# Start-up of the first layer: split input loads, early first projection tiles, and renumbered PSUM tiles for the first norm

A Trainium2 kernel in raw Bass, reviewed for correctness before it was run.

## The reference

~~~python
import functools
import jax
import jax.numpy as jnp
from jax import lax
import numpy as np
D_MODEL = 1024
BATCH = 1
SEQ = 512
DEPTH = 2
DEC_BATCH = 8
DEC_SEQ = 4
PAST_LEN = 2048
PAGE_SIZE = 128
N_AB = (DEPTH + 1) // 2
N_C = DEPTH // 2
CONV_W = D_MODEL // 2
CONV_K = 3
N_HEADS = 8
NOPE_DIM = 64
ROPE_DIM = 32
V_DIM = 64
KV_RANK = 256
Q_RANK = 384
ROPE_THETA = 10000.0
ATTN_SCALE = (NOPE_DIM + ROPE_DIM) ** -0.5
Q_BLOCK = 128
MIX_WIDTH_AB = CONV_W + N_HEADS * V_DIM
IN_AB = 3 * CONV_W + Q_RANK + KV_RANK + ROPE_DIM
CHUNK = 128
GMLP_WIDTH = D_MODEL
GMLP_GROUPS = 8
GMLP_GROUP_W = GMLP_WIDTH // GMLP_GROUPS
D_FF = 4 * D_MODEL
PLE_DIM = 256
EPS = 1e-6
kernel_name = 'hybrid_conv_mla_gmlp_decoder_step'
def _rms(x, g):
    xf = x.astype(jnp.float32)
    y = xf * lax.rsqrt(jnp.mean(xf * xf, axis=-1, keepdims=True) + EPS)
    return (y * g.astype(jnp.float32)).astype(x.dtype)
def _split_last(z, sizes):
    parts, off = [], 0
    for s in sizes:
        parts.append(z[..., off:off + s])
        off += s
    return parts
def _rope_tables(pos):
    inv = ROPE_THETA ** (-jnp.arange(0, ROPE_DIM, 2, dtype=jnp.float32) / ROPE_DIM)
    ang = pos.astype(jnp.float32)[:, None] * inv[None, :]
    return jnp.cos(ang), jnp.sin(ang)
def _rope(x, cos, sin):
    half = ROPE_DIM // 2
    shape = (1, cos.shape[0]) + (1,) * (x.ndim - 3) + (half,)
    c = cos.reshape(shape)
    s = sin.reshape(shape)
    xf = x.astype(jnp.float32)
    x1, x2 = xf[..., :half], xf[..., half:]
    return jnp.concatenate([x1 * c - x2 * s, x2 * c + x1 * s], axis=-1).astype(x.dtype)
def _mla_attend_causal(q_lat, q_pe, ckv, kpe):
    b, t, h, r = q_lat.shape
    n_blk = t // Q_BLOCK
    qb = q_lat.reshape(b, n_blk, Q_BLOCK, h, r).transpose(1, 0, 2, 3, 4)
    pb = q_pe.reshape(b, n_blk, Q_BLOCK, h, ROPE_DIM).transpose(1, 0, 2, 3, 4)
    kpos = jnp.arange(t)
    def block(args):
        ql, qp, i = args
        s = jnp.einsum('bqhr,bkr->bhqk', ql, ckv) + jnp.einsum('bqhp,bkp->bhqk', qp, kpe)
        qpos = i * Q_BLOCK + jnp.arange(Q_BLOCK)
        s = jnp.where(kpos[None, :] <= qpos[:, None], s.astype(jnp.float32) * ATTN_SCALE, -jnp.inf)
        pr = jax.nn.softmax(s, axis=-1).astype(ckv.dtype)
        return jnp.einsum('bhqk,bkr->bqhr', pr, ckv)
    o = lax.map(block, (qb, pb, jnp.arange(n_blk)))
    return o.transpose(1, 0, 2, 3, 4).reshape(b, t, h, r)
def _mla_attend_paged(q_lat, q_pe, ckv, kpe, pool_ckv, pool_kpe, page_table):
    b, t, h, r = q_lat.shape
    past_c = pool_ckv[page_table]
    past_p = pool_kpe[page_table]
    n_pages, page = past_c.shape[1], past_c.shape[2]
    n_past = n_pages * page
    s_past = (jnp.einsum('bthr,bnsr->bhtns', q_lat, past_c)
              + jnp.einsum('bthp,bnsp->bhtns', q_pe, past_p)).reshape(b, h, t, n_past)
    s_new = jnp.einsum('bthr,bkr->bhtk', q_lat, ckv) + jnp.einsum('bthp,bkp->bhtk', q_pe, kpe)
    causal = jnp.tril(jnp.ones((t, t), dtype=bool))
    s_new = jnp.where(causal, s_new.astype(jnp.float32) * ATTN_SCALE, -jnp.inf)
    s = jnp.concatenate([s_past.astype(jnp.float32) * ATTN_SCALE, s_new], axis=-1)
    pr = jax.nn.softmax(s, axis=-1).astype(ckv.dtype)
    pr_past = pr[..., :n_past].reshape(b, h, t, n_pages, page)
    return (jnp.einsum('bhtns,bnsr->bthr', pr_past, past_c)
            + jnp.einsum('bhtk,bkr->bthr', pr[..., n_past:], ckv))
def _conv_mla_mixer(a, conv_prev, cos, sin, w_in, conv_w, q_norm, w_uq, kv_norm, w_uk, w_uv, w_out, attend):
    b, t, _ = a.shape
    hc, gc, gb, cq, ckv, kpe = _split_last(a @ w_in, (CONV_W, CONV_W, CONV_W, Q_RANK, KV_RANK, ROPE_DIM))
    up = jnp.concatenate([conv_prev, gc * hc], axis=1)
    conv = conv_w[0] * up[:, 0:t]
    for k in range(1, CONV_K):
        conv = conv + conv_w[k] * up[:, k:k + t]
    y_conv = gb * conv
    conv_state = up[:, t:]
    ckv = _rms(ckv, kv_norm)
    kpe = _rope(kpe, cos, sin)
    q = (_rms(cq, q_norm) @ w_uq).reshape(b, t, N_HEADS, NOPE_DIM + ROPE_DIM)
    q_nope = q[..., :NOPE_DIM]
    q_pe = _rope(q[..., NOPE_DIM:], cos, sin)
    q_lat = jnp.einsum('bthn,rhn->bthr', q_nope, w_uk)
    o_lat = attend(q_lat, q_pe, ckv, kpe)
    y_att = jnp.einsum('bthr,rhv->bthv', o_lat, w_uv).reshape(b, t, N_HEADS * V_DIM)
    y = jnp.concatenate([y_conv, y_att], axis=-1) @ w_out
    return y, conv_state, ckv, kpe
def _chunk_gmlp_mixer(a, w_in, v_norm, w_s, b_s, w_out):
    b, t, _ = a.shape
    z = jax.nn.gelu(a @ w_in, approximate=False)
    u = z[..., :GMLP_WIDTH]
    v = _rms(z[..., GMLP_WIDTH:], v_norm)
    n_chunks = -(-t // CHUNK)
    vp = jnp.pad(v, ((0, 0), (0, n_chunks * CHUNK - t), (0, 0)))
    vp = vp.reshape(b, n_chunks, CHUNK, GMLP_GROUPS, GMLP_GROUP_W)
    ws = jnp.where(jnp.tril(jnp.ones((CHUNK, CHUNK), dtype=bool)), w_s, jnp.zeros_like(w_s))
    s = jnp.einsum('gts,bcsgd->bctgd', ws, vp) + b_s.T[None, None, :, :, None]
    s = s.reshape(b, n_chunks * CHUNK, GMLP_WIDTH)[:, :t]
    return (u * s) @ w_out, v
def _sqrelu_mlp(a, w1, w2):
    hid = jnp.maximum(a @ w1, 0)
    return (hid * hid) @ w2
def _trunk(x, p, pos0, conv_prev, attend_fns, prm):
    b, t, _ = x.shape
    cos, sin = _rope_tables(pos0 + jnp.arange(t, dtype=jnp.int32))
    h = x
    conv_out, ckv_out, kpe_out, v_out = [], [], [], []
    for i in range(DEPTH):
        j = i // 2
        a = _rms(h, prm['norm_mix'][i])
        if i % 2 == 0:
            y, cs, ckv, kpe = _conv_mla_mixer(
                a, conv_prev[j], cos, sin, prm['w_in_ab'][j], prm['conv_w'][j], prm['q_norm'][j],
                prm['w_uq'][j], prm['kv_norm'][j], prm['w_uk'][j], prm['w_uv'][j], prm['w_out_ab'][j],
                attend_fns[j])
            conv_out.append(cs)
            ckv_out.append(ckv)
            kpe_out.append(kpe)
        else:
            y, v = _chunk_gmlp_mixer(a, prm['w_in_c'][j], prm['v_norm'][j], prm['w_s'][j],
                                     prm['b_s'][j], prm['w_out_c'][j])
            v_out.append(v)
        h = h + y
        h = h + _sqrelu_mlp(_rms(h, prm['norm_ffn'][i]), prm['w_ff1'][i], prm['w_ff2'][i])
        gate = jax.nn.sigmoid(_rms(h, prm['norm_ple'][i]) @ prm['w_ple_gate'][i])
        h = h + gate * (p[i] @ prm['w_ple'][i])
    return _rms(h, prm['norm_f']), conv_out, ckv_out, kpe_out, v_out
def setup_inputs(seed: int = 0) -> dict:
    key = jax.random.key(seed)
    k = jax.random.split(key, 29)
    f32 = jnp.float32
    def nrm(kk, shape, scale):
        return jax.random.normal(kk, shape, f32) * scale
    def gain(kk, shape):
        return 1.0 + 0.05 * jax.random.normal(kk, shape, f32)
    n_pages = PAST_LEN // PAGE_SIZE
    n_used = DEC_BATCH * n_pages
    n_pool = n_used + n_used // 4
    page_table = jax.random.permutation(k[5], n_pool)[:n_used].reshape(DEC_BATCH, n_pages).astype(jnp.int32)
    return {
        'x_prompt': nrm(k[0], (BATCH, SEQ, D_MODEL), 1.0),
        'x_sample': nrm(k[1], (DEC_BATCH, DEC_SEQ, D_MODEL), 1.0),
        'cache_ckv': nrm(k[2], (N_AB, n_pool, PAGE_SIZE, KV_RANK), 1.0),
        'cache_kpe': nrm(k[3], (N_AB, n_pool, PAGE_SIZE, ROPE_DIM), 1.0),
        'state_conv': nrm(k[4], (N_AB, DEC_BATCH, CONV_K - 1, CONV_W), 1.0),
        'page_table': page_table,
        'p_prompt': nrm(k[6], (DEPTH, BATCH, SEQ, PLE_DIM), 1.0),
        'p_sample': nrm(k[7], (DEPTH, DEC_BATCH, DEC_SEQ, PLE_DIM), 1.0),
        'norm_mix': gain(k[8], (DEPTH, D_MODEL)),
        'w_in_ab': nrm(k[9], (N_AB, D_MODEL, IN_AB), D_MODEL ** -0.5),
        'conv_w': nrm(k[10], (N_AB, CONV_K, CONV_W), CONV_K ** -0.5),
        'q_norm': gain(k[11], (N_AB, Q_RANK)),
        'w_uq': nrm(k[12], (N_AB, Q_RANK, N_HEADS * (NOPE_DIM + ROPE_DIM)), Q_RANK ** -0.5),
        'kv_norm': gain(k[13], (N_AB, KV_RANK)),
        'w_uk': nrm(k[14], (N_AB, KV_RANK, N_HEADS, NOPE_DIM), KV_RANK ** -0.5),
        'w_uv': nrm(k[15], (N_AB, KV_RANK, N_HEADS, V_DIM), KV_RANK ** -0.5),
        'w_out_ab': nrm(k[16], (N_AB, MIX_WIDTH_AB, D_MODEL), MIX_WIDTH_AB ** -0.5),
        'w_in_c': nrm(k[17], (N_C, D_MODEL, 2 * GMLP_WIDTH), D_MODEL ** -0.5),
        'v_norm': gain(k[18], (N_C, GMLP_WIDTH)),
        'w_s': nrm(k[19], (N_C, GMLP_GROUPS, CHUNK, CHUNK), CHUNK ** -0.5),
        'b_s': 1.0 + 0.02 * jax.random.normal(k[20], (N_C, GMLP_GROUPS, CHUNK), f32),
        'w_out_c': nrm(k[21], (N_C, GMLP_WIDTH, D_MODEL), GMLP_WIDTH ** -0.5),
        'norm_ffn': gain(k[22], (DEPTH, D_MODEL)),
        'w_ff1': nrm(k[23], (DEPTH, D_MODEL, D_FF), D_MODEL ** -0.5),
        'w_ff2': nrm(k[24], (DEPTH, D_FF, D_MODEL), D_FF ** -0.5),
        'norm_ple': gain(k[25], (DEPTH, D_MODEL)),
        'w_ple_gate': nrm(k[26], (DEPTH, D_MODEL, D_MODEL), D_MODEL ** -0.5),
        'w_ple': nrm(k[27], (DEPTH, PLE_DIM, D_MODEL), PLE_DIM ** -0.5),
        'norm_f': gain(k[28], (D_MODEL,)),
    }
def reference(x_prompt, x_sample, cache_ckv, cache_kpe, state_conv, page_table, p_prompt, p_sample,
              norm_mix, w_in_ab, conv_w, q_norm, w_uq, kv_norm, w_uk, w_uv, w_out_ab,
              w_in_c, v_norm, w_s, b_s, w_out_c, norm_ffn, w_ff1, w_ff2, norm_ple, w_ple_gate, w_ple, norm_f):
    prm = dict(norm_mix=norm_mix, w_in_ab=w_in_ab, conv_w=conv_w, q_norm=q_norm, w_uq=w_uq,
               kv_norm=kv_norm, w_uk=w_uk, w_uv=w_uv, w_out_ab=w_out_ab, w_in_c=w_in_c,
               v_norm=v_norm, w_s=w_s, b_s=b_s, w_out_c=w_out_c, norm_ffn=norm_ffn, w_ff1=w_ff1,
               w_ff2=w_ff2, norm_ple=norm_ple, w_ple_gate=w_ple_gate, w_ple=w_ple, norm_f=norm_f)
    conv_zero = jnp.zeros((x_prompt.shape[0], CONV_K - 1, CONV_W), x_prompt.dtype)
    y_prompt, conv_p, ckv_p, kpe_p, _ = _trunk(
        x_prompt, p_prompt, 0, [conv_zero] * N_AB, [_mla_attend_causal] * N_AB, prm)
    attend_s = [functools.partial(_mla_attend_paged, pool_ckv=cache_ckv[j], pool_kpe=cache_kpe[j],
                                  page_table=page_table) for j in range(N_AB)]
    y_sample, conv_s, ckv_s, kpe_s, v_s = _trunk(
        x_sample, p_sample, PAST_LEN, [state_conv[j] for j in range(N_AB)], attend_s, prm)
    conv_prompt = jnp.stack(conv_p)
    conv_sample = jnp.stack(conv_s)
    ckv_prompt = jnp.stack(ckv_p)
    kpe_prompt = jnp.stack(kpe_p)
    ckv_sample = jnp.stack(ckv_s)
    kpe_sample = jnp.stack(kpe_s)
    v_sample = jnp.stack(v_s)
    return (y_prompt, y_sample, conv_prompt, conv_sample, ckv_prompt, kpe_prompt, ckv_sample, kpe_sample, v_sample)
_drawn_inputs = setup_inputs
def setup_inputs(seed=0):
    import zlib
    import numpy as np
    out = dict(_drawn_inputs(seed))
    spreads = {}
    factors = {'cache_kpe': 4.731, 'q_norm': 8.0, 'b_s': 23.213, 'norm_ple': 20.516}
    for name, (base, spread) in spreads.items():
        noise = np.random.default_rng([zlib.crc32(name.encode()), seed]).standard_normal(out[name].shape)
        drawn = base * np.exp(spread * noise) if base else spread * noise
        out[name] = jnp.asarray(drawn.astype(out[name].dtype))
    for name, factor in factors.items():
        out[name] = (out[name] * factor).astype(out[name].dtype)
    return out
~~~

## The kernel before

This version passed the check below.

Parts that the change does not touch are left out, as marked.

~~~python
from contextlib import ExitStack
import numpy as np
import concourse.bass as bass
from concourse import mybir
P = 128
D = 1024
KD = D // P
TP, NB, TD = 512, 8, 4
TS = NB * TD
T = TP + TS
TH = T // 2
CW, H, NOPE, ROPE, VD, R, QR = 512, 8, 64, 32, 64, 256, 384
PAGE, NPG, POOL, PAST = 128, 16, 160, 2048
DFF, PLE = 4096, 256
EPS = 1e-6
SCALE = float(NOPE + ROPE) ** -0.5
UNIT = 2048
SLOTS = 4
U_INAB, N_INAB = 0, 9
U_OUTAB = U_INAB + N_INAB
U_FFN = [U_OUTAB + 4, 0]
U_PLE = [U_FFN[0] + 32, 0]
U_INC = U_PLE[0] + 5
U_OUTC = U_INC + 8
U_FFN[1] = U_OUTC + 4
U_PLE[1] = U_FFN[1] + 32
N_UNITS = U_PLE[1] + 5
T_N0 = 0
T_COL = [1, 2, 3, 4, 5, 6, 7, 10, 11, 21, 22, 23, 24, 25, 26, 27, 28, 29]
T_NQ, T_NKV = 8, 9
T_UQ = 12
T_QL = T_UQ + 8
T_UK = 30
T_UV = T_UK + 4
T_OUTAB = T_UV + 4
T_N1 = T_OUTAB + 8
T_PP = [T_N1 + 1, 0]
T_NP = [T_PP[0] + 8, 0]
T_GATE = [T_NP[0] + 1, 0]
T_N3 = T_GATE[0] + 8
T_INC = T_N3 + 1
T_NV = T_INC + 16
T_SP = T_NV + 1
T_OUTC = T_SP + 16
T_N4 = T_OUTC + 8
T_PP[1] = T_N4 + 1
T_NP[1] = T_PP[1] + 8
T_GATE[1] = T_NP[1] + 1
T_NF = T_GATE[1] + 8
H_OUTAB = 0
H_FFN = [8, 0]
H_GATE = [16, 0]
H_OUTC = 24
H_FFN[1] = 32
H_GATE[1] = 40
NPR = H * 4
ORDER = P1, P3, P2, P6, P5, P7, P4 = range(7)
READ = [P2, P6, P3, P7, P5, P4]
GROUPS = 32
BANKS = 6
# ... lines 61 to 69 left out
def tiles_through(u):
    for first, tile, per in ((U_PLE[1] + 1, T_GATE[1], 2), (U_PLE[1], T_PP[1], 8),
                             (U_OUTC, T_OUTC, 2), (U_INC, T_INC, 2), (U_PLE[0] + 1, T_GATE[0], 2),
                             (U_PLE[0], T_PP[0], 8), (U_OUTAB, T_OUTAB, 2)):
        if u >= first:
            return tile + per * (u - first + 1)
    return T_COL[2 * u + 1] + 1
def build(nc, a):
    F = mybir.dt.float32
    ACT = mybir.ActivationFunctionType
    ALU = mybir.AluOpType
    AX = mybir.AxisListType.X
    ctx = ExitStack()
    with ctx:
        def sb(name, shape, dt=F):
            return ctx.enter_context(nc.sbuf_tensor(name, shape, dt))
        def sem(name):
            return ctx.enter_context(nc.semaphore(name))
        h = sb("h", [P, KD, T])
        A = sb("A", [P, KD, T])
        B = sb("B", [P, KD, T])
        XIN, HID = (A, B), (B, A)
# ... lines 92 to 99 left out
        S = arena[:, 16192:26432]
# ... lines 101 to 107 left out
        psum = ctx.enter_context(nc.psum_tensor("psum", [P, 8, 512], F))
# ... lines 109 to 116 left out
        Q = arena[:, 0:4352].rearrange("p (h t) -> p h t", h=H)
# ... lines 118 to 123 left out
        PW = PAST + 32
# ... lines 125 to 140 left out
        ctails = arena[:, 27296:27368]
        stt = arena[:, 27368:27432].rearrange("p (c b t) -> p c b t", c=4, b=NB)
        A_flat = A[:, :, :].rearrange("p k t -> p (k t)")
        K = A_flat[:, 0:4096].rearrange("p (h n) -> p h n", h=H)
# ... lines 145 to 149 left out
        UPS = TP + 2
        ups = lambda c, o, n: up[:, c % 2, UPS:UPS + 48].rearrange("p (b t) -> p b t", b=NB)[:, :, o:o + n]
        tok = lambda x: x.rearrange("p (b t) -> p b t", b=NB)
        rope = B
        stat = lambda g, i, n=1: small[:, 32 + 24 * g + i:32 + 24 * g + i + n]
        Pp = rbuf
        pp = stage
        v = S[:, 0:KD * T].rearrange("p (k t) -> p k t", k=KD)
        vtk = S[:, 4352:4352 + 4096].rearrange("p (i n) -> p i n", i=4)
        vts = S[0:32, 8448:8448 + 1024]
        pemb = S[:, 8448 + 512:8448 + 512 + 2 * T].rearrange("p (k t) -> p k t", k=2)
        quarter = lambda u, i, j: ring[:, u % SLOTS, :].rearrange("p (c j i m) -> p c j i m", c=4, j=2, i=2)[:, :, j, i, :]
        wsum = lambda g, n: S[:, 2048 * (g % 2):2048 * (g % 2) + 2048].rearrange("p (n c m) -> p n c m", n=4, c=4)[:, n - 1]
        work = lambda n: S[:, 4096 + TH * n:4096 + TH * n + TH]
        p1_of, c11_of, c12_of = (lambda g: work(g % 2)), (lambda g: work(2 + g % 2)), (lambda g: work(4 + g % 2))
        u2, u3, u4, c2 = work(6), work(7), work(8), work(9)
        stage_f = stage[:, :, :].rearrange("p c t -> p (c t)")
        XT = stage_f[:, 0:16 * TH].rearrange("p (n c t) -> p n c t", n=4, c=4)
        HT = stage_f[:, 16 * TH:32 * TH].rearrange("p (n c t) -> p n c t", n=4, c=4)
        bank = lambda g, n: psum[:, (7 * g + n) % BANKS, 0:TH]
        N1, N2 = slice(0, TH), slice(TH, T)
        slot = lambda t: psum[:, 2 * slot_of(t):2 * slot_of(t) + 2, :]
        halves = lambda x: x.rearrange("p (a t) -> p a t", a=2)
        pv = lambda t: slot(t)[:, :, 0:TH]
        w_loaded = [sem(f"w_loaded{i}") for i in range(SLOTS)]
        x_loaded = sem("x_loaded")
        c_loaded = sem("c_loaded")
        attw_loaded = sem("attw_loaded")
        spw_loaded = sem("spw_loaded")
        pemb_loaded = sem("pemb_loaded")
        ids_loaded = sem("ids_loaded")
        vidx_loaded = sem("vidx_loaded")
        k_loaded = [sem(f"k_loaded{i}") for i in range(4)]
        v_loaded = [sem(f"v_loaded{i}") for i in range(2)]
        vidx_step = sem("vidx_step")
        consts = sem("consts")
        psum_full = sem("psum_full")
        psum_free = sem("psum_free")
        x_ready = sem("x_ready")
        sq_ready = sem("sq_ready")
        sum_step = sem("sum_step")
        var_ready = sem("var_ready")
        root_done = sem("root_done")
        rstd_done = sem("rstd_done")
        h_done = sem("h_done")
        hid_ready = sem("hid_ready")
        act_x = sem("act_x")
# ... lines 197 to 219 left out
        ot_full = sem("ot_full")
        ol_ready = sem("ol_ready")
        sy_full = sem("sy_full")
        sy_ready = sem("sy_ready")
        prod = sem("prod")
        wsum_ready = sem("wsum_ready")
        xt_ready = sem("xt_ready")
        ht_ready = sem("ht_ready")
        p1_read = sem("p1_read")
        dve_read = sem("dve_read")
        c11_ready = sem("c11_ready")
        c12_ready = sem("c12_ready")
        relu_done = sem("relu_done")
        hid11_ready = sem("hid11_ready")
        hid12_ready = sem("hid12_ready")
        hid2_ready = sem("hid2_ready")
        scale_ready = sem("scale_ready")
        stored = sem("stored")
        block = ctx.enter_context(nc.Block())
        @block.sync
        def _(sp):
            sp.dma_start(h[:], a["xT"].rearrange("(k p) t -> p k t", p=P)).then_inc(x_loaded, 16)
            sp.dma_start(gains[:], a["gains"]).then_inc(c_loaded, 16)
            sp.dma_start(ident[:], a["ident"]).then_inc(c_loaded, 16)
            sp.dma_start(masks[:], a["masks"]).then_inc(c_loaded, 16)
            sp.dma_start(rope[:, 4:6, :], a["rope"]).then_inc(c_loaded, 16)
            sp.dma_start(stt.rearrange("p c b t -> p (c b t)"), a["state"]).then_inc(c_loaded, 16)
            def unit(u):
                for l in range(2):
                    if U_FFN[l] <= u - SLOTS < U_PLE[l]:
                        sp.wait_ge(prod, done(GROUPS * l + u - SLOTS - U_FFN[l], P4))
                        break
                else:
                    if u >= SLOTS:
                        sp.wait_ge(psum_full, tiles_through(u - SLOTS))
                sp.dma_start(ring[:, u % SLOTS, :], a["weights"][u]).then_inc(w_loaded[u % SLOTS], 16)
            for u in range(4):
                unit(u)
            sp.dma_start(arena[:, 4352:10496], a["attw"]).then_inc(attw_loaded, 16)
            sp.dma_start(vidx[:], a["vidx"]).then_inc(vidx_loaded, 16)
            sp.dma_start(pt[:], a["page_table"]).then_inc(ids_loaded, 16)
            sp.wait_ge(ids_loaded, 16)
            def keys(s):
                if s >= 4:
                    sp.wait_ge(k_scored, s // 2 - 1)
                _, pages = nc.values_load_multi_w_load_instructions(pt[0:1, 4 * s:4 * s + 4], engines=[sp.engine],
                                                                    min_val=0, max_val=POOL - 1)
                for bb in range(4):
                    sp.dma_start(kring[:, s % 4, bb, :, :].rearrange("p c n -> p (c n)"),
                                 a["keys"][bass.ds(pages[bb], 1), :, :].rearrange("o p n -> (o p) n"))\
                      .then_inc(k_loaded[s % 4], 16)
            for s in range(4):
                keys(s)
            for u in range(4, 9):
                unit(u)
            for s in range(4, 20):
                keys(s)
            for u in range(U_OUTAB, U_OUTAB + 4):
                unit(u)
            sp.wait_ge(dve_x, 4)
            sp.dma_start(a["ckvT"].rearrange("(k p) t -> p k t", p=P), ckv).then_inc(stored, 16)
            sp.wait_ge(conv_done, 1)
            sp.dma_start(a["kpeT"], ssum[64:96, :]).then_inc(stored, 16)
            sp.dma_start(a["convp"].rearrange("p c t -> p (c t)"), ctails[:, 0:8]).then_inc(stored, 16)
            sp.dma_start(a["convs"].rearrange("p c b t -> p (c b t)"), ctails[:, 8:72]).then_inc(stored, 16)
            for s in range(20, 32):
                keys(s)
            for u in range(U_FFN[0], U_PLE[0]):
                unit(u)
            sp.dma_start(pemb[:], a["pemb"][0]).then_inc(pemb_loaded, 16)
            for u in range(U_PLE[0], U_FFN[1]):
                unit(u)
                if u == U_INC:
                    sp.wait_ge(psum_full, T_NP[0])
# ... lines 294 to 298 left out
            for u in range(U_FFN[1], U_PLE[1]):
                unit(u)
            sp.wait_ge(stored, 80)
            sp.dma_start(pemb[:], a["pemb"][1]).then_inc(pemb_loaded, 16)
            for u in range(U_PLE[1], N_UNITS):
                unit(u)
            for m in range(KD):
                sp.wait_ge(dve_x, 6 + m)
# ... lines 307 to 309 left out
        def _(pool):
            pool.memset(ones[:], 1.0).then_inc(consts, 1)
            pool.memset(up[:, :, 0:2], 0.0).then_inc(consts, 1)
            pool.wait_ge(vidx_loaded, 16)
            pool.tensor_scalar(vidx[:, 0, :], vidx[:, 0, :], 64, None, ALU.mult).then_inc(vidx_step, 1)
            pool.wait_ge(vidx_step, 1)
            pool.tensor_tensor(vidx[:, 0, :], vidx[:, 0, :], vidx[:, 1, :], ALU.add).then_inc(vidx_step, 1)
            pool.wait_ge(vidx_step, 2)
            rows = a["rows"].rearrange("o (i t) r -> (o i) (t r)", t=2)
            pool.wait_ge(psum_full, T_QL + 1)
            for s in range(16):
                if s >= 2:
                    pool.wait_ge(v_used, s - 1)
                for bb in range(4):
                    pool.indirect_dma_start(
                        vring[:, s % 2, bb, :], None, rows,
                        bass.IndirectOffsetOnAxis(ap=vidx[:, 0, 4 * s + bb:4 * s + bb + 1], axis=0))\
                        .then_inc(v_loaded[s % 2], 16)
        @block.tensor
        def _(pe):
            def free(t):
                if t >= 3:
                    pe.wait_ge(psum_free, t - 3 if t >= T_OUTAB else t - 2)
            def ones_tile(t, chunks):
                free(t)
                for n, c in enumerate(chunks):
                    for i in range(2):
                        last = pe.matmul(slot(t)[:, i, 0:TH], ones[:], c[:, TH * i:TH * i + TH],
                                         start=n == 0, stop=n == len(chunks) - 1)
                last.then_inc(psum_full, 1)
            def tile(t, lhs, x, ks, x_sem=None, x_base=0, q=None, q_tiles=0, q_x=0):
                if q is None:
                    free(t)
                else:
                    pe.wait_ge(psum_free, q * q_tiles + (t - 3))
                for k in range(ks):
                    if x_sem is not None:
                        pe.wait_ge(x_sem, x_base + k + 1 if q is None or not q_x else q * q_x + (x_base + k + 1))
                    for i in range(2):
                        w = lhs(k)
                        last = pe.matmul(slot(t)[0:w.shape[-1], i, 0:TH], w, x[:, k, TH * i:TH * i + TH],
                                         start=k == 0, stop=k == ks - 1)
                last.then_inc(psum_full, 1)
# ... lines 353 to 383 left out
            def ffn(l):
                pe.wait_ge(psum_free, T_PP[l] - 1)
                for q in range(4):
                    for j in range(4):
                        g = GROUPS * l + 8 * q + j
                        group(g, U_FFN[l] + 8 * q + j, XIN[l], XT, (x_ready, lambda c: 8 * (1 + 3 * l) + 2 * c + 2),
                              None, lambda c, n: None, xt_ready, lambda c: 4 * l + c + 1)
                        if q == 0 and j == 0:
                            pe.wait_ge(sum_step, 8 * (2 + 3 * l))
                            ones_tile(T_PP[l] - 1, [ssum[:, :]])
                    for j in range(4):
                        g = GROUPS * l + 8 * q + 4 + j
                        f = 16 * l + 4 * q
                        group(g, U_FFN[l] + 8 * q + 4 + j, HID[l], HT, (hid11_ready, lambda c: f + c + 1),
                              hid2_ready, lambda c, n: 2 * (f + c) + 1 + n, ht_ready, lambda c: f + c + 1)
            def banks_read(g, n):
                pe.wait_ge(p1_read, g + 1)
                pe.wait_ge(dve_read, 6 * g + n + 1)
            def ple(l):
                u = U_PLE[l]
                pe.wait_ge(pemb_loaded, 16 * (l + 1))
                pe.wait_ge(w_loaded[u % SLOTS], 16 * (u // SLOTS + 1))
                w = ring[:, u % SLOTS, :].rearrange("p (k m) -> p k m", k=2)
                for m in range(8):
                    if m == 1:
                        banks_read(GROUPS * (l + 1) - 1, READ.index(P4))
                    tile(T_PP[l] + m, lambda k: w[:, k, m * P:(m + 1) * P], pemb, 2)
                pe.wait_ge(sum_step, 8 * (3 + 3 * l))
                ones_tile(T_NP[l], [ssum[:, :]])
                for j in range(4):
                    unit_tiles(u + 1 + j, T_GATE[l] + 2 * j, 2, XIN[l], x_ready, 8 * (2 + 3 * l))
            pe.wait_ge(consts, 2)
            pe.wait_ge(sum_step, 8)
            ones_tile(T_N0, [ssum[:, :]])
            def in_ab(n):
                u = n // 2
                if n % 2 == 0:
                    pe.wait_ge(w_loaded[u % SLOTS], 16 * (u // SLOTS + 1))
                w = ring[:, u % SLOTS, :].rearrange("p (k m) -> p k m", k=KD)
                tile(T_COL[n], lambda k: w[:, k, (n % 2) * P:(n % 2 + 1) * P], A, KD, x_ready, 0)
            for n in range(7):
                in_ab(n)
            pe.wait_ge(act_x, 5)
            ones_tile(T_NQ, [qsq[:, i, :] for i in range(3)])
            ones_tile(T_NKV, [qsq[:, i, :] for i in range(3, 5)])
            in_ab(7)
            in_ab(8)
            pe.wait_ge(attw_loaded, 16)
            pe.wait_ge(dve_x, 3)
            for m in range(8):
                tile(T_UQ + m, lambda k: wuq[:, k, m * P:(m + 1) * P], cq, 3)
            pe.wait_ge(qs_ready, 1)
            free(T_QL)
            qlat = slot(T_QL).rearrange("p a (c r) -> p a c r", c=4)
            for hd in range(H):
                rows = slice(64 * (hd % 2), 64 * (hd % 2) + 64)
                for c in range(3):
                    n = 96 if c < 2 else 64
                    pe.matmul(qlat[0:n, hd % 2, c, hd // 2 * 32:hd // 2 * 32 + 32], wukT[rows, hd // 2, 96 * c:96 * c + n],
                              qs[rows, hd // 2, :], start=True, stop=True)
            for c in range(2):
                last = pe.transpose(qlat[0:32, c, 3, :], ckv[:, c, TP:T], ident[:])
            last.then_inc(psum_full, 1)
            def score_pair(m):
# ... lines 448 to 465 left out
            def turn(g, n):
# ... lines 467 to 470 left out
                if n < 4:
                    for j in range(4):
                        first = 512 * n + 256 * (j // 2) + j % 2
                        last = pe.transpose(psum[:, 4 + n % 2, j * P:(j + 1) * P], Ps[:, first:first + 255:2], ident[:])
                else:
                    last = pe.transpose(psum[0:32, 4, 0:P], Ps[:, PAST:PW], ident[:])
                last.then_inc(st_full, 1)
            def values_pair(g, r):
# ... lines 479 to 521 left out
            def paged(n):
# ... lines 523 to 540 left out
                elif n == 33:
                    turn_out(1)
            pe.wait_ge(psum_free, T_OUTAB)
            for n in range(NPR + 2):
                if n < NPR:
# ... lines 546 to 583 left out
            ple(0)
            pe.wait_ge(sum_step, 32)
            ones_tile(T_N3, [ssum[:, :]])
            for j in range(8):
# ... lines 588 to 591 left out
            for g in range(8):
                t = T_SP + 2 * g
                free(t)
                for i in range(4):
                    pe.transpose(slot(t)[:, 0, i * P:(i + 1) * P], v[:, g, i * P:(i + 1) * P], ident[:])
                pe.transpose(slot(t)[0:32, 1, 0:P], v[:, g, TP:T], ident[:]).then_inc(psum_full, 1)
                t += 1
                pe.wait_ge(psum_free, t)
                for i in range(4):
                    pe.matmul(slot(t)[:, 0, i * P:(i + 1) * P], vtk[:, i, g * P:(g + 1) * P], wsM[:, g, :],
                              start=True, stop=True)
                pe.matmul(slot(t)[:, 1, 0:32], vts[:, g * P:(g + 1) * P], wsSM[:, g, :],
                          start=True, stop=True).then_inc(psum_full, 1)
            pe.wait_ge(psum_free, T_OUTC)
            for j in range(4):
                unit_tiles(U_OUTC + j, T_OUTC + 2 * j, 2, HID[1], None, 0)
            ffn(1)
            ple(1)
            pe.wait_ge(sum_step, 56)
            ones_tile(T_NF, [ssum[:, :]])
        @block.scalar
        def _(act):
            def norm_chunk(n, h_base, X, m):
                if h_base is not None:
                    act.wait_ge(h_done, h_base + m + 1)
                act.activation(X[:, m, :], h[:, m, :], ACT.Copy, scale=gain(n, m)).then_inc(x_ready, 1)
                if 8 * n + m >= 2:
                    act.wait_ge(sum_step, 8 * n + m - 1)
                act.activation(sq[:, m % 2, :], h[:, m, :], ACT.Square).then_inc(sq_ready, 1)
            def norm_in(n, h_base, last_reader, X):
                if last_reader:
                    act.wait_ge(psum_full, last_reader)
# ... lines 624 to 628 left out
            def copy_p1(g):
                act.wait_ge(prod, done(g, P1))
                if g >= 2:
                    act.wait_ge(dve_read, 6 * (g - 2) + READ.index(P6) + 1)
                act.activation(p1_of(g), bank(g, P1), ACT.Copy).then_inc(p1_read, 1)
            def up_group(l, g, f, j):
                act.wait_ge(c11_ready, f + 1)
                act.activation(c11_of(f), c11_of(f), ACT.Relu).then_inc(relu_done, 1)
                act.wait_ge(relu_done, 2 * f + 1)
                act.activation(HID[l][:, 2 * j, N1], c11_of(f), ACT.Square).then_inc(hid11_ready, 1)
                act.wait_ge(c12_ready, f + 1)
                act.activation(c12_of(f), c12_of(f), ACT.Relu).then_inc(relu_done, 1)
                act.wait_ge(relu_done, 2 * f + 2)
                act.activation(HID[l][:, 2 * j, N2], c12_of(f), ACT.Square).then_inc(hid12_ready, 1)
            def hidden(l):
                for q in range(4):
                    for j in range(4):
                        copy_p1(GROUPS * l + 8 * q + j)
                        up_group(l, GROUPS * l + 8 * q + j, 16 * l + 4 * q + j, j)
                    for j in range(4):
                        copy_p1(GROUPS * l + 8 * q + 4 + j)
                        if q == 3 and j:
                            norm_chunk(2 + 3 * l, H_FFN[l], XIN[l], 2 * j - 2)
                            norm_chunk(2 + 3 * l, H_FFN[l], XIN[l], 2 * j - 1)
                norm_chunk(2 + 3 * l, H_FFN[l], XIN[l], 6)
                norm_chunk(2 + 3 * l, H_FFN[l], XIN[l], 7)
            def gates(l):
                for m in range(9):
                    if m < 8:
                        act.wait_ge(psum_free, T_GATE[l] + m + 1)
                        act.activation(rbuf[:, m % 2, :], rbuf[:, m % 2, :], ACT.Sigmoid).then_inc(act_x, 1)
                    if m:
                        norm_chunk(3 + 3 * l, H_GATE[l], HID[l], m - 1)
            act.wait_ge(x_loaded, 16)
            act.wait_ge(c_loaded, 80)
            norm_in(0, None, 0, XIN[0])
            root(0, rstd[:])
            for i in range(5):
                act.wait_ge(psum_free, T_COL[i] + 1)
                act.activation(qsq[:, i, :], cq[:, i, :] if i < 3 else ckv[:, i - 3, :], ACT.Square).then_inc(act_x, 1)
            root(1, sq[:, 0, :])
            root(2, sq[:, 1, :])
            def raw(g, r):
                act.wait_ge(k_scored, 2 * (4 * g + r) + 2)
                if g:
                    act.wait_ge(st_full, 5)
                act.activation(Ps[:, 512 * r:512 * r + 512], psum[:, 4, :], ACT.Copy).then_inc(sc_copied, 1)
            def soft(g, n):
                act.wait_ge(s_max, g + 1)
                piece = Ps[:, 512 * n:512 * n + 512] if n < 4 else Ps[:, PAST:PW]
                act.activation(piece, piece, ACT.Exp, bias=stat(g, 8), scale=SCALE if n < 4 else 1.0,
                               accum_out=stat(g, 11 + n)).then_inc(s_exp, 1)
            def out_scaled(g):
                act.wait_ge(o_full, g + 1)
                act.wait_ge(s_inv, g + 1)
                if g:
                    act.wait_ge(ot_full, 1)
                act.activation(oT, psum[:, 5, 0:R], ACT.Copy, scale=stat(g, 10)).then_inc(oT_ready, 1)
            def paged(n):
                if n < 16 and n % 4 == 3:
                    raw(1, n // 4)
                elif n == 16:
                    out_scaled(0)
                elif 17 <= n < 22:
                    soft(1, n - 17)
                elif n == 32:
                    out_scaled(1)
            for r in range(4):
# ... lines 697 to 699 left out
            for n in range(NPR + 1):
                if n < NPR:
# ... lines 702 to 705 left out
                    act.activation(Pp[:, n % 2, 0:(i + 1) * P], psum[:, n % 2, 0:(i + 1) * P], ACT.Exp,
                                   bias=small[:, 8 + n % 2:9 + n % 2], scale=SCALE,
                                   accum_out=small[:, 12 + n % 2:13 + n % 2]).then_inc(pexp, 1)
                paged(n)
# ... lines 710 to 722 left out
            for m in range(16):
                act.wait_ge(psum_free, T_INC + m + 1)
                dst = stage[:, 8 + m, :] if m < 8 else v[:, m - 8, :]
                act.activation(dst, rbuf[:, m % 2, :], ACT.Gelu).then_inc(act_x, 1)
            act.wait_ge(psum_full, T_NV)
            act.wait_ge(act_x, 5 + 8 + 16)
            for m in range(8):
                act.activation(A[:, m, :], v[:, m, :], ACT.Square).then_inc(act_x, 1)
            root(5, sq[:, 0, :])
            norm_in(4, H_OUTC, T_NV + 1, XIN[1])
# ... lines 733 to 737 left out
        def _(dve):
# ... lines 739 to 745 left out
            def sum_sq(n, m):
                dve.wait_ge(sq_ready, 8 * n + m + 1)
                if m:
                    dve.wait_ge(sum_step, 8 * n + m)
                    dve.tensor_tensor(ssum[:], ssum[:], sq[:, m % 2, :], ALU.add).then_inc(sum_step, 1)
                else:
                    dve.tensor_copy(ssum[:], sq[:, 0, :]).then_inc(sum_step, 1)
            def norm_root(n, t, x, width):
                full(t)
                dve.tensor_scalar(halves(x), pv(t), 1.0 / width, EPS, ALU.mult, ALU.add).then_inc(var_ready, 1)
                dve.wait_ge(var_ready, n + 1)
                dve.nop().then_inc(psum_free, 1)
                dve.wait_ge(root_done, n + 1)
                dve.reciprocal(x, x).then_inc(rstd_done, 1)
                dve.wait_ge(rstd_done, n + 1)
            def add_h(t0, base, n, l):
                for m in range(8):
# ... lines 763 to 767 left out
                    dve.wait_ge(h_done, base + m + 1)
                    dve.nop().then_inc(psum_free, 1)
                    if m:
                        sum_sq(n, m - 1)
                        if m % 2 == 0:
                            dve.wait_ge(x_ready, 8 * (1 + 3 * l) + m)
                            token_sums(XIN[l], XT, m // 2 - 1, xt_ready)
                dve.wait_ge(x_ready, 8 * (1 + 3 * l) + 8)
                token_sums(XIN[l], XT, 3, xt_ready)
                sum_sq(n, 7)
# ... lines 778 to 827 left out
            def up_group(l, g, f, j, mid=None):
                X = HID[l]
# ... lines 830 to 839 left out
            def down_group(l, g, j):
# ... lines 841 to 843 left out
                combine(g, c11_of(g), c12_of(g), lambda: add(2 * j, N1, c11_of(g)), lambda: add(2 * j, N2, c12_of(g)),
                        lambda: add(2 * j + 1, N2, c2), lambda: add(2 * j + 1, N1, c2))
            def scale(l):
                t = T_PP[l] - 1
                full(t)
                dve.tensor_scalar(halves(rstd[:]), pv(t), 1.0 / D, EPS, ALU.mult, ALU.add).then_inc(scale_ready, 1)
                dve.wait_ge(scale_ready, 2 * l + 1)
                dve.nop().then_inc(psum_free, 1)
                dve.reciprocal(rstd[:], rstd[:]).then_inc(scale_ready, 1)
                dve.wait_ge(scale_ready, 2 * l + 2)
# ... lines 854 to 868 left out
            def ple(l, n_root, n):
                for m in range(8):
                    full(T_PP[l] + m)
                    dve.tensor_copy(halves(pp[:, m, :]), pv(T_PP[l] + m)).then_inc(psum_free, 1)
                norm_root(n_root, T_NP[l], rstd[:], D)
                for m in range(9):
                    if m < 8:
                        t = T_GATE[l] + m
                        full(t)
                        dve.tensor_tensor(halves(rbuf[:, m % 2, :]), pv(t), halves(rstd[:]), ALU.mult)\
                           .then_inc(psum_free, 1)
                    if m:
                        k = m - 1
# ... lines 882 to 887 left out
                sum_sq(n, 7)
            dve.wait_ge(consts, 2)
            for m in range(8):
                sum_sq(0, m)
            norm_root(0, T_N0, rstd[:], D)
            def scaled(n, out):
                full(T_COL[n])
                dve.tensor_tensor(halves(out), pv(T_COL[n]), halves(rstd[:]), ALU.mult).then_inc(psum_free, 1)
            def conv(c):
                hc, gc, gb = (stg[:, (3 * c + i) % 4, :] for i in range(3))
                b = c % 2
                dve.wait_ge(psum_free, T_COL[3 * c + 8] + 1)
                link(dve.tensor_tensor(up[:, b, 2:UPS], gc[:, 0:TP], hc[:, 0:TP], ALU.mult))
                link(dve.tensor_copy(ups(c, 0, 2), stt[:, c, :, :]))
# ... lines 902 to 938 left out
                dve.wait_ge(ot_full, g + 1)
                dve.tensor_copy(olat[:, :, P * g:P * g + P], psum[:, 5, 0:R].rearrange("p (c r) -> p c r", c=2))\
                   .then_inc(ol_ready, 1)
            def paged(n):
                if n < 16 and n % 4 == 3:
                    raw_max(1, n // 4)
                elif n == 16:
                    soft_max(1)
                elif n == 17:
                    out_turned(0)
                elif 18 <= n < 23:
                    if n == 18:
                        dve.wait_ge(o_full, 1)
                    turned(1, n - 18)
                elif n == 23:
                    inverse(1)
                elif n == 33:
                    out_turned(1)
            for n in range(6):
                scaled(n, cq[:, n, :] if n < 3 else ckv[:, n - 3, :] if n < 5 else kx)
            scaled(6, stg[:, 0, :])
            dve.wait_ge(c_loaded, 80)
            norm_root(1, T_NQ, sq[:, 0, :], QR)
            for i in range(3):
                link(dve.scalar_tensor_tensor(cq[:, i, :], cq[:, i, :], qgain(i), sq[:, 0, :], ALU.mult, ALU.mult))
            dve.nop().then_inc(dve_x, 3)
            norm_root(2, T_NKV, sq[:, 1, :], R)
            for i in range(2):
                link(dve.scalar_tensor_tensor(ckv[:, i, :], ckv[:, i, :], kvgain(i), sq[:, 1, :], ALU.mult, ALU.mult))
            dve.nop().then_inc(dve_x, 1)
            scaled(7, stg[:, 1, :])
            scaled(8, stg[:, 2, :])
            link(dve.tensor_tensor(rbuf[64:96, 0, :], kx[0:32, :], rope[0:32, 4, :], ALU.mult))
            link(dve.tensor_tensor(rbuf[64:96, 1, :], kx[32:64, :], rope[32:64, 5, :], ALU.mult))
            link(dve.tensor_tensor(ssum[64:96, :], rbuf[64:96, 0, :], rbuf[64:96, 1, :], ALU.add))
            for c in range(4):
                full(T_UQ + c)
                link(dve.tensor_copy(qs[:, c, :], slot(T_UQ + c)[:, 1, TH - TS:TH]))
                link(dve.tensor_copy(halves(Q[0:64, 2 * c, :]), pv(T_UQ + c)[0:64]))
                link(dve.tensor_copy(halves(Q[0:64, 2 * c + 1, :]), pv(T_UQ + c)[64:128]))
                dve.nop().then_inc(psum_free, 1)
            dve.nop().then_inc(qs_ready, 1)
            for c in range(2):
                for s in range(2):
                    t = T_UQ + 4 + 2 * c + s
                    full(t)
                    link(dve.tensor_tensor(halves(rbuf[:, s, :]), pv(t), halves(rope[:, 4 + s, :]), ALU.mult))
                    dve.nop().then_inc(psum_free, 1)
                for j in range(4):
                    link(dve.tensor_tensor(Q[64:96, 4 * c + j, :], rbuf[32 * j:32 * j + 32, 0, :],
# ... lines 989 to 999 left out
            link(dve.tensor_copy(ckv_tok.rearrange("p (c r) -> p c r", c=2), qlat[0:32, :, 3, :]))
            dve.nop().then_inc(psum_free, 1)
            link(dve.tensor_copy(knew[0:96, 0, :], ckv[0:96, 0, TP:T]))
            link(dve.tensor_copy(knew[0:32, 1, :], ckv[96:128, 0, TP:T]))
# ... lines 1004 to 1006 left out
            link(dve.tensor_copy(knew[32:64, 2, :], ckv[96:128, 1, TP:T]))
            link(dve.tensor_copy(knew[64:96, 2, :], ssum[64:96, TP:T]))
            dve.nop().then_inc(ql_ready, 1)
            conv(0)
# ... lines 1011 to 1021 left out
            for c in range(4):
                full(T_UK + c)
                link(dve.tensor_copy(K[0:64, 2 * c, :], slot(T_UK + c)[0:64, 0, :]))
                link(dve.tensor_copy(K[0:64, 2 * c + 1, :], slot(T_UK + c)[64:128, 0, :]))
                dve.nop().then_inc(psum_free, 1)
            for i in range(4):
                turned(0, i)
                full(T_UV + i)
                dve.tensor_copy(vtok[:, i, :], slot(T_UV + i)[:, 0, :]).then_inc(psum_free, 1)
            dve.wait_ge(psum_free, T_OUTAB)
            turned(0, 4)
            inverse(0)
# ... lines 1034 to 1067 left out
            for m in range(16):
                t = T_INC + m
                full(t)
                if m >= 2:
                    dve.wait_ge(act_x, 5 + 8 + m - 1)
                dve.tensor_tensor(halves(rbuf[:, m % 2, :]), pv(t), halves(rstd[:]), ALU.mult).then_inc(psum_free, 1)
            dve.wait_ge(spw_loaded, 48)
            for g in range(8):
# ... lines 1076 to 1081 left out
            for g in range(8):
# ... lines 1083 to 1086 left out
                link(dve.tensor_copy(vts[:, g * P:(g + 1) * P], slot(t)[0:32, 1, 0:P]))
                dve.nop().then_inc(psum_free, 1)
                t += 1
                full(t)
# ... lines 1091 to 1096 left out
                link(dve.tensor_tensor(HID[1][:, g, :], rbuf[:, 0, :], u, ALU.mult))
                dve.nop().then_inc(psum_free, 1)
            dve.wait_ge(stored, 80)
            weight_sums(GROUPS, 0)
# ... lines 1101 to 1104 left out
            norm_root(7, T_NF, rstd[:], D)
            dve.wait_ge(x_ready, 56)
            for m in range(8):
                dve.tensor_tensor(A[:, m, :], A[:, m, :], rstd[:], ALU.mult).then_inc(dve_x, 1)
OUTS = {"yT": (D, T), "ckvT": (R, T), "kpeT": (ROPE, T), "convp": (P, 4, 2), "convs": (P, 4, NB, 2), "vT": (D, TS)}
def lay_out(i):
# ... lines 1111 to 1152 left out
    pos = np.concatenate([np.arange(TP), PAST + np.tile(np.arange(TD), NB)]).astype(f)
# ... lines 1154 to 1161 left out
    out = {
# ... lines 1163 to 1168 left out
        "vidx": np.stack([np.concatenate([np.repeat(ids.reshape(16, 2, 4)[:, j].reshape(1, -1), 64, 0) for j in range(2)], 0),
                          np.tile(r[:, None] % 64, (1, 64)).astype(np.int32)], 1),
# ... lines 1171 to 1174 left out
        "wsS": np.tile(ws[:, :TD, :TD].transpose(2, 0, 1), (NB, 1, NB)),
        "wsT": ws.transpose(2, 0, 1),
        "bias": np.concatenate([n["b_s"][0], np.tile(n["b_s"][0][:, :TD], (1, NB))], 1).reshape(1, -1),
    }
    return {k: np.ascontiguousarray(x) for k, x in out.items()}
def kernel(**inputs):
# ... lines 1181 to 1184 left out
    aps = {k: nc.dram_tensor(f"in_{k}", x.shape, mybir.dt.from_np(x.dtype), kind="ExternalInput").ap()
           for k, x in arrays.items()}
    for k, shape in OUTS.items():
        aps[k] = nc.dram_tensor(f"out_{k}", shape, mybir.dt.float32, kind="ExternalOutput").ap()
# ... lines 1189 to 1197 left out
~~~

## The change

The change shortens the kernel's start. The input arrives in four chunks, each with its own semaphore, interleaved with the first weight units and constants. The scalar engine scales all eight chunks first and squares them afterwards. The tensor engine runs the first two input-projection tiles before the first norm's ones-matmul. `T_N0` and `T_COL` are renumbered to the new PSUM order, and `free` gets a special case for the two tiles that follow the norm.

~~~diff
--- before.py
+++ after.py
@@ -24,10 +24,10 @@
 U_OUTC = U_INC + 8
 U_FFN[1] = U_OUTC + 4
 U_PLE[1] = U_FFN[1] + 32
 N_UNITS = U_PLE[1] + 5
-T_N0 = 0
-T_COL = [1, 2, 3, 4, 5, 6, 7, 10, 11, 21, 22, 23, 24, 25, 26, 27, 28, 29]
+T_N0 = 2
+T_COL = [0, 1, 3, 4, 5, 6, 7, 10, 11, 21, 22, 23, 24, 25, 26, 27, 28, 29]
 T_NQ, T_NKV = 8, 9
 T_UQ = 12
 T_QL = T_UQ + 8
 T_UK = 30
@@ -171,9 +171,10 @@
         slot = lambda t: psum[:, 2 * slot_of(t):2 * slot_of(t) + 2, :]
         halves = lambda x: x.rearrange("p (a t) -> p a t", a=2)
         pv = lambda t: slot(t)[:, :, 0:TH]
         w_loaded = [sem(f"w_loaded{i}") for i in range(SLOTS)]
-        x_loaded = sem("x_loaded")
+        x_loaded = [sem(f"x_loaded{i}") for i in range(4)]
+        gains_loaded = sem("gains_loaded")
         c_loaded = sem("c_loaded")
         attw_loaded = sem("attw_loaded")
         spw_loaded = sem("spw_loaded")
         pemb_loaded = sem("pemb_loaded")
@@ -237,14 +238,8 @@
         stored = sem("stored")
         block = ctx.enter_context(nc.Block())
         @block.sync
         def _(sp):
-            sp.dma_start(h[:], a["xT"].rearrange("(k p) t -> p k t", p=P)).then_inc(x_loaded, 16)
-            sp.dma_start(gains[:], a["gains"]).then_inc(c_loaded, 16)
-            sp.dma_start(ident[:], a["ident"]).then_inc(c_loaded, 16)
-            sp.dma_start(masks[:], a["masks"]).then_inc(c_loaded, 16)
-            sp.dma_start(rope[:, 4:6, :], a["rope"]).then_inc(c_loaded, 16)
-            sp.dma_start(stt.rearrange("p c b t -> p (c b t)"), a["state"]).then_inc(c_loaded, 16)
             def unit(u):
                 for l in range(2):
                     if U_FFN[l] <= u - SLOTS < U_PLE[l]:
                         sp.wait_ge(prod, done(GROUPS * l + u - SLOTS - U_FFN[l], P4))
@@ -252,10 +247,21 @@
                 else:
                     if u >= SLOTS:
                         sp.wait_ge(psum_full, tiles_through(u - SLOTS))
                 sp.dma_start(ring[:, u % SLOTS, :], a["weights"][u]).then_inc(w_loaded[u % SLOTS], 16)
-            for u in range(4):
-                unit(u)
+            sp.dma_start(gains[:], a["gains"]).then_inc(gains_loaded, 16)
+            xT = a["xT"].rearrange("(k p) t -> p k t", p=P)
+            for i in range(4):
+                sp.dma_start(h[:, 2 * i:2 * i + 2, :], xT[:, 2 * i:2 * i + 2, :]).then_inc(x_loaded[i], 16)
+                if i == 0:
+                    unit(0)
+            unit(1)
+            sp.dma_start(ident[:], a["ident"]).then_inc(c_loaded, 16)
+            sp.dma_start(masks[:], a["masks"]).then_inc(c_loaded, 16)
+            unit(2)
+            sp.dma_start(rope[:, 4:6, :], a["rope"]).then_inc(c_loaded, 16)
+            sp.dma_start(stt.rearrange("p c b t -> p (c b t)"), a["state"]).then_inc(c_loaded, 16)
+            unit(3)
             sp.dma_start(arena[:, 4352:10496], a["attw"]).then_inc(attw_loaded, 16)
             sp.dma_start(vidx[:], a["vidx"]).then_inc(vidx_loaded, 16)
             sp.dma_start(pt[:], a["page_table"]).then_inc(ids_loaded, 16)
             sp.wait_ge(ids_loaded, 16)
@@ -327,9 +333,11 @@
                         .then_inc(v_loaded[s % 2], 16)
         @block.tensor
         def _(pe):
             def free(t):
-                if t >= 3:
+                if t in (T_N0 + 1, T_N0 + 2):
+                    pe.wait_ge(psum_free, t - 1)
+                elif t >= 3:
                     pe.wait_ge(psum_free, t - 3 if t >= T_OUTAB else t - 2)
             def ones_tile(t, chunks):
                 free(t)
                 for n, c in enumerate(chunks):
@@ -411,18 +419,20 @@
                 pe.wait_ge(sum_step, 8 * (3 + 3 * l))
                 ones_tile(T_NP[l], [ssum[:, :]])
                 for j in range(4):
                     unit_tiles(u + 1 + j, T_GATE[l] + 2 * j, 2, XIN[l], x_ready, 8 * (2 + 3 * l))
-            pe.wait_ge(consts, 2)
-            pe.wait_ge(sum_step, 8)
-            ones_tile(T_N0, [ssum[:, :]])
             def in_ab(n):
                 u = n // 2
                 if n % 2 == 0:
                     pe.wait_ge(w_loaded[u % SLOTS], 16 * (u // SLOTS + 1))
                 w = ring[:, u % SLOTS, :].rearrange("p (k m) -> p k m", k=KD)
                 tile(T_COL[n], lambda k: w[:, k, (n % 2) * P:(n % 2 + 1) * P], A, KD, x_ready, 0)
-            for n in range(7):
+            in_ab(0)
+            in_ab(1)
+            pe.wait_ge(consts, 2)
+            pe.wait_ge(sum_step, 8)
+            ones_tile(T_N0, [ssum[:, :]])
+            for n in range(2, 7):
                 in_ab(n)
             pe.wait_ge(act_x, 5)
             ones_tile(T_NQ, [qsq[:, i, :] for i in range(3)])
             ones_tile(T_NKV, [qsq[:, i, :] for i in range(3, 5)])
@@ -658,11 +668,17 @@
                         act.wait_ge(psum_free, T_GATE[l] + m + 1)
                         act.activation(rbuf[:, m % 2, :], rbuf[:, m % 2, :], ACT.Sigmoid).then_inc(act_x, 1)
                     if m:
                         norm_chunk(3 + 3 * l, H_GATE[l], HID[l], m - 1)
-            act.wait_ge(x_loaded, 16)
-            act.wait_ge(c_loaded, 80)
-            norm_in(0, None, 0, XIN[0])
+            act.wait_ge(gains_loaded, 16)
+            for m in range(8):
+                if m % 2 == 0:
+                    act.wait_ge(x_loaded[m // 2], 16)
+                act.activation(A[:, m, :], h[:, m, :], ACT.Copy, scale=gain(0, m)).then_inc(x_ready, 1)
+            for m in range(8):
+                if m >= 2:
+                    act.wait_ge(sum_step, m - 1)
+                act.activation(sq[:, m % 2, :], h[:, m, :], ACT.Square).then_inc(sq_ready, 1)
             root(0, rstd[:])
             for i in range(5):
                 act.wait_ge(psum_free, T_COL[i] + 1)
                 act.activation(qsq[:, i, :], cq[:, i, :] if i < 3 else ckv[:, i - 3, :], ACT.Square).then_inc(act_x, 1)
@@ -956,9 +972,10 @@
                     out_turned(1)
             for n in range(6):
                 scaled(n, cq[:, n, :] if n < 3 else ckv[:, n - 3, :] if n < 5 else kx)
             scaled(6, stg[:, 0, :])
-            dve.wait_ge(c_loaded, 80)
+            dve.wait_ge(gains_loaded, 16)
+            dve.wait_ge(c_loaded, 64)
             norm_root(1, T_NQ, sq[:, 0, :], QR)
             for i in range(3):
                 link(dve.scalar_tensor_tensor(cq[:, i, :], cq[:, i, :], qgain(i), sq[:, 0, :], ALU.mult, ALU.mult))
             dve.nop().then_inc(dve_x, 3)
~~~

## The check

The check is the build for the chip, then a run in the instruction-level simulator with its race detector on. The run must end, and the outputs must be finite and agree with the reference within bounds. The ways it can end:

A. it passes
B. a data race: two accesses to the same memory (SBUF, PSUM or DRAM) that nothing orders, a PSUM bank conflict among them
C. a semaphore race: a wait that different increments can meet, or an increment or clear that is not ordered with a wait and can change what the wait sees
D. deadlock or hang: instructions wait on each other for ever, whether the build finds the cycle, the simulator stops, or the run times out
E. NaN or inf turns up in an output or on the way
F. wrong values: finite, but they differ from the reference by more than the check allows
G. a read of memory that was never written or still holds another tile's data, or an access out of bounds
H. the build refuses the kernel: no space, an operand or instruction that the hardware rules do not allow, or a check of the builder such as low-precision accumulation
I. the chip stops the program with an error

## The review, before the run

**PSUM tile order on the tensor engine.** Issue order is now tile 0 (`in_ab(0)`), 1 (`in_ab(1)`), 2 (`T_N0`), then 3 onward, so `psum_full` still counts tiles in number order. The vector engine runs `norm_root(0, T_N0, ...)` before `scaled(0, ...)`, so slots are freed in the order 2, 0, 1, 3, 4. `psum_free` therefore means:
- 1: norm tile read
- 2: `scaled(0)` done
- 3: `scaled(1)` done
- 4: `scaled(2)` done

**Slot reuse.** The waits imply three slots here. Tile 3 reuses tile 0's slot and waits for 2. Tile 4 reuses tile 1's slot and waits for 3. Tile 5 reuses the norm's slot and waits for 3. Tile 6 needs 4 and waits for 4. All safe. Tiles 0 to 2 wait for nothing, so there is no cycle.

**Other readers of the numbering.**
- `tiles_through(0)` gives `T_COL[1] + 1` = 2, which covers both tiles that read ring slot 0. Safe.
- `conv` waits on `T_COL[3 * c + 8] + 1`, which is 12 or more and unchanged. Safe.
- The scalar engine runs `act.wait_ge(psum_free, T_COL[i] + 1)` before squaring `cq[:, i, :]` into `qsq`. This line is untouched, and it assumes that `psum_free` reaches t + 1 when tile t has been evacuated.

**Working out that last wait.**
- i = 0: `T_COL[0] + 1` was 2 and is now 1. The value 1 comes from the nop in `norm_root(0)`, which precedes the reciprocal and `scaled(0)`. Nothing makes the scalar engine wait for the write of `cq[:, 0, :]`.
- i = 1: the wait is for 2, which means `scaled(0)` is done. The read of `cq[:, 1, :]` is unordered with `scaled(1)`.
- i = 2: the wait is for 4, which is `scaled(2)`. Correct, and i = 3 and 4 are correct too.

No other edge closes the gap. The scalar engine's preceding step is `root(0, rstd[:])`. The vector engine then waits for `root_done`, takes the reciprocal, waits for `rstd_done`, and only then writes `cq[:, 0, :]`. The Square can start straight after the root, so it normally reads before the write. Two engines touch the same SBUF bytes with no ordering. The early read probably sees bytes not yet written, which the simulator fills with NaN. Those values would enter `T_NQ` and the query norm. This wait deserves the least trust.

**Input loads.** Each `x_loaded[i]` gets one 16 and covers chunks 2i and 2i + 1. The scalar engine waits on it at even m before reading `h`. The later Square loop follows all four waits. Safe.

**Constants.** `c_loaded` now gets four increments, 64 in all, matching `dve.wait_ge(c_loaded, 64)`. Gains have their own semaphore, awaited by both users. The tensor engine first uses `ident` after `qs_ready`, which follows the vector engine's wait. Safe, unless a line not shown still expects 80.

**Square and sum buffers.** `act.wait_ge(sum_step, m - 1)` for m >= 2 is the old formula at n = 0, so the double buffer in `sq` holds. `x_ready` still reaches 8. `A` is written in the order in which `tile` waits for it. Safe.

**Weights.** Units 0 to 3 go to four distinct ring slots without waits. Only their order among the loads changed. Safe.

**Build and numerics.** Shapes, dtypes and arithmetic are as before.

The race detector should report the `cq` conflict. A NaN or unwritten-read report on the same bytes is the main alternative.

A 2%, B 72%, C 2%, D 2%, E 10%, F 3%, G 8%, H 1%, I 0%.

Forecast: B

## The result

The version read memory that it had not written, or went out of bounds.

~~~text
RuntimeError: Attempt to read data for sbuf tensor arena (id: 14) accessed memory that's uninitialized
~~~

## The repair

A later version passed the same check. Against the failing version:

~~~diff
--- before.py
+++ after.py
@@ -674,19 +674,19 @@
                 if m % 2 == 0:
                     act.wait_ge(x_loaded[m // 2], 16)
                 act.activation(A[:, m, :], h[:, m, :], ACT.Copy, scale=gain(0, m)).then_inc(x_ready, 1)
             for m in range(8):
                 if m >= 2:
                     act.wait_ge(sum_step, m - 1)
                 act.activation(sq[:, m % 2, :], h[:, m, :], ACT.Square).then_inc(sq_ready, 1)
             root(0, rstd[:])
             for i in range(5):
-                act.wait_ge(psum_free, T_COL[i] + 1)
+                act.wait_ge(psum_free, max(T_COL[i] + 1, i + 2))
                 act.activation(qsq[:, i, :], cq[:, i, :] if i < 3 else ckv[:, i - 3, :], ACT.Square).then_inc(act_x, 1)
             root(1, sq[:, 0, :])
             root(2, sq[:, 1, :])
             def raw(g, r):
                 act.wait_ge(k_scored, 2 * (4 * g + r) + 2)
                 if g:
                     act.wait_ge(st_full, 5)
                 act.activation(Ps[:, 512 * r:512 * r + 512], psum[:, 4, :], ACT.Copy).then_inc(sc_copied, 1)
             def soft(g, n):
~~~

## Why

**The fault.** It comes from a change of order whose effect reaches a line the change left alone:

`act.wait_ge(psum_free, T_COL[i] + 1)`

The next line squares `cq[:, i, :]` (or `ckv[:, i - 3, :]`) into `qsq`. The wait relies on a rule: the tile numbered t is the (t + 1)th to be freed. Before the change the norm was tile 0, and the column tiles 1, 2, 3 and so on were freed after it in number order, so the rule held.

After the change the tensor engine fills tiles 0 and 1 with columns 0 and 1, and the norm is `T_N0 = 2`. The vector engine still runs `norm_root(0, T_N0, rstd[:], D)` before the `scaled(n, ...)` loop. It frees tiles in the order 2, 0, 1, 3, 4, 5. `psum_free` therefore counts: 1 after the norm's tile is read, 2 after `scaled(0)`, 3 after `scaled(1)`, 4 after `scaled(2)`, 5 and 6 after `scaled(3)` and `scaled(4)`.

The waits are then:
- i = 0: waits for 1, needs 2.
- i = 1: waits for 2, needs 3.
- i = 2, 3, 4: wait for 4, 5, 6, which is what they need.

**How the message comes about.** In `norm_root` the vector engine writes the variance, bumps `psum_free` to 1 with a nop, and waits for `root_done`. The scalar engine finishes `root(0, rstd[:])` and goes straight to the loop. The value 1 comes from that nop, which does not wait for the root. The vector engine still has to run the reciprocal, wait for `rstd_done` and run `scaled(0)`, which is the first visible write of `cq[:, 0, :]`. The Square at i = 0 thus reads ahead of that write. The simulator refuses the read: "accessed memory that's uninitialized", in "sbuf tensor arena".

**The repair.** It changes one line, to `max(T_COL[i] + 1, i + 2)`. The values become 2, 3, 4, 5, 6, each equal to the count after the matching `scaled(i)`. `scaled` puts `.then_inc(psum_free, 1)` on the instruction that writes the chunk, so reaching the count means the chunk is written. This is a cure: it restores the missing edge and does not merely initialise the bytes. With the visible numbers `i + 2` alone gives the same five values, so the `max` adds nothing.

The rest of the change has nothing to do with the failure: the four `x_loaded` semaphores, `gains_loaded`, the `c_loaded` count of 64, the reordered loads, the special case in `free` and the split of scaling from squaring. The repair shows none of them altered, and the later version passed.

**What is not settled.** The message names `arena` but no instruction and no trip. The definition of `cq` is left out, so its place in `arena` is inferred from the repair's effect. That i = 0 was the refused read follows from the arithmetic. Whether i = 1, one count short as well, would have been refused or reported as a race was not run.

## On a chip

It would most likely do harm: with nothing ordering the Square after `scaled(0)`, the scalar engine could square whatever `cq` held before, and the sum of squares behind the query norm could be wrong without any error. This rests on the code's order and on the Trainium skill, "Trainium Architecture — The Big Picture", which says the engines run in parallel and are ordered only by semaphores; no run on a chip is shown.

## The review in hindsight

The review named the cause: the untouched `psum_free` wait, with the right counts for i = 0, 1 and 2. It chose the wrong letter.

The step that went wrong is "The race detector should report the `cq` conflict." A race report needs two accesses, and the review had already worked out that normally only one would have happened by then: "The Square can start straight after the root, so it normally reads before the write." At that moment the reciprocal, the wait on `rstd_done` and `scaled(0)` all still lay ahead, and nothing visible writes `cq` before `scaled(0)`. A simulator that refuses a read of unwritten bytes stops there, before there is a second access to conflict with.

The review came close with "The early read probably sees bytes not yet written, which the simulator fills with NaN", but then put 8% on G. Asking which check sees the first offending instruction first would have moved the weight there.

## What to carry to other kernels

When tiles are renumbered or an operation moves in the issue order, list every wait that computes its threshold from a tile number, including those on lines the change does not touch. Recount the semaphore in the order in which the releasing engine increments it, which need not be the order in which tiles are filled. When a wait is too low, ask whether the producer has run at all by then: if the early read comes first and the bytes were never written, the uninitialised-read check can stop the run before that race is reported.
